# A change to a kernel

A Trainium2 kernel in Tile for eight cores. Each change is traced through the code before it is run; then its result is given, and at the end why.

## The inputs

From the reference program:

~~~python
D_MODEL = 1024
BATCH = 1
SEQ = 256
DEPTH = 1
CHUNK = 64
N_META = 16
CONV_CH = D_MODEL
CONV_WIDTH = 31
FOX_HEADS = 16
FOX_HEAD_DIM = 64
FOX_WIDTH = FOX_HEADS * FOX_HEAD_DIM
Q_BLOCK = 128
N_EXPERTS = 32
TOP_K = 4
D_EXPERT = D_MODEL
SWIGLU_ALPHA = 1.702
SWIGLU_LIMIT = 7.0
MOE_BLOCK = 256
RMS_EPS = 1e-5
LN_EPS = 1e-5
FORGET_BIAS_INIT = 3.0
OFF_GLU = 0
OFF_Q = OFF_GLU + 2 * CONV_CH
OFF_K = OFF_Q + FOX_WIDTH
OFF_V = OFF_K + FOX_WIDTH
OFF_F = OFF_V + FOX_WIDTH
OFF_GA = OFF_F + FOX_HEADS
OFF_GB = OFF_GA + D_MODEL
IN_COLS = OFF_GB + D_MODEL
kernel_name = 'hybrid_conv_fox_moe_streaming_block'
_drawn_inputs = setup_float32
def setup_float32(seed: int = 0) -> dict:
    key = jax.random.key(0)
    ks = jax.random.split(key, 24)
    f32 = jnp.float32
    nrm = lambda k, shape, s: jax.random.normal(k, shape, f32) * s
    b_in = nrm(ks[4], (DEPTH, IN_COLS), 0.02).at[:, OFF_F:OFF_GA].add(FORGET_BIAS_INIT)
    return {
        'x': nrm(ks[0], (BATCH, SEQ, D_MODEL), 1.0),
        'meta_tokens': nrm(ks[1], (N_META, D_MODEL), 1.0),
        'attn_norm_g': 1.0 + nrm(ks[2], (DEPTH, D_MODEL), 0.05),
        'w_in': nrm(ks[3], (DEPTH, D_MODEL, IN_COLS), D_MODEL ** -0.5),
        'b_in': b_in,
        'conv_w': nrm(ks[5], (DEPTH, CONV_WIDTH, CONV_CH), CONV_WIDTH ** -0.5),
        'conv_b': nrm(ks[6], (DEPTH, CONV_CH), 0.02),
        'conv_ln_g': 1.0 + nrm(ks[7], (DEPTH, CONV_CH), 0.05),
        'conv_ln_b': nrm(ks[8], (DEPTH, CONV_CH), 0.02),
        'w_conv_out': nrm(ks[9], (DEPTH, CONV_CH, D_MODEL), CONV_CH ** -0.5),
        'w_attn_out': nrm(ks[10], (DEPTH, FOX_WIDTH, D_MODEL), FOX_WIDTH ** -0.5),
        'w_mix_out': nrm(ks[11], (DEPTH, D_MODEL, D_MODEL), D_MODEL ** -0.5),
        'ffn_norm_g': 1.0 + nrm(ks[12], (DEPTH, D_MODEL), 0.05),
        'router_w': nrm(ks[13], (DEPTH, D_MODEL, N_EXPERTS), D_MODEL ** -0.5),
        'router_b': nrm(ks[14], (DEPTH, N_EXPERTS), 0.01),
        'w_gu': nrm(ks[15], (DEPTH, N_EXPERTS, D_MODEL, 2 * D_EXPERT), D_MODEL ** -0.5),
        'b_gu': nrm(ks[16], (DEPTH, N_EXPERTS, 2 * D_EXPERT), 0.01),
        'w_down': nrm(ks[17], (DEPTH, N_EXPERTS, D_EXPERT, D_MODEL), D_EXPERT ** -0.5),
        'b_down': nrm(ks[18], (DEPTH, N_EXPERTS, D_MODEL), 0.01),
        'final_norm_g': 1.0 + nrm(ks[19], (D_MODEL,), 0.05),
    }
def setup_float32(seed=0):
    import zlib
    import numpy as np
    out = dict(_drawn_inputs(seed))
    spreads = {}
    factors = {'b_gu': 8.0, 'b_down': 8.0}
    for name, (base, spread) in spreads.items():
        noise = np.random.default_rng([zlib.crc32(name.encode()), seed]).standard_normal(out[name].shape)
        drawn = base * np.exp(spread * noise) if base else spread * noise
        out[name] = __import__('jax').numpy.asarray(drawn.astype(out[name].dtype))
    for name, factor in factors.items():
        out[name] = (out[name] * factor).astype(out[name].dtype)
    return out
def setup_inputs():
    return {k: jnp.asarray(v).astype(jnp.bfloat16) for k, v in setup_float32(0).items()}
~~~

## The kernel

This version passes the check below. Parts that the changes do not touch are left out, as marked.

~~~python
import contextlib
import concourse.bass as bass
from concourse import mybir
BF = mybir.dt.bfloat16
F32 = mybir.dt.float32
OP = mybir.AluOpType
AF = mybir.ActivationFunctionType
AXL = mybir.AxisListType
GROUP = [list(range(8))]
AX = ("core_a", "core_b", "hbm")
CAP = 64
NE = 4
def input_shard_spec():
    return {
        "w_gu": (None, AX, None, None),
        "w_down": (None, AX, None, None),
        "b_gu": (None, AX, None),
        "b_down": (None, AX, None),
        "conv_w": (None, None, AX),
        "conv_b": (None, AX),
        "conv_ln_g": (None, AX),
        "conv_ln_b": (None, AX),
# ... lines 23 to 26 left out
def kernel(tc, ins, outs):
# ... lines 28 to 30 left out
    with es:
        const = es.enter_context(tc.tile_pool(name="const", bufs=1))
        wp = es.enter_context(tc.tile_pool(name="wp", bufs=8))
# ... lines 34 to 36 left out
        early = mid.enter_context(tc.tile_pool(name="early", bufs=1))
        xt = early.tile([128, 2, 1024], BF, name="xt")
        mt = early.tile([16, 1024], BF, name="mt")
        weights = [[wp.tile([128, 8, 1024], BF, name="wt") for _ in range(3)]]
# ... lines 41 to 44 left out
        rowa = early.tile([39, 128], BF, name="rowa")
        rowb = early.tile([10, 128], BF, name="rowb")
# ... lines 47 to 50 left out
        wf = early.tile([128, 8, 4], BF, name="wf")
        bf4 = early.tile([4, 1], BF, name="bf4")
        wgrp = {}
        chain = []
        DEPTH = 4
        def sload(out, in_, throttle=True):
            d = nc.sync.dma_start(out=out, in_=in_)
            if throttle and len(chain) >= DEPTH:
                tc.add_manual_dep(d.ins, chain[-DEPTH].ins.name, mybir.DependencyInfo(mybir.DependencyClass.Sync, mybir.DependencyReason.DATA), reason="dma depth")
            chain.append(d)
        def wcols(name, off, throttle=True):
            w = early.tile([128, 8, 128], BF, name="w_" + name, tag="wg", bufs=5)
            for hf in range(2):
                sload(w[:, 4 * hf:4 * hf + 4, :], win[:, 4 * hf:4 * hf + 4, bass.ds(sp_pid * 128 + off, 128)], throttle)
            wgrp[name] = w
        wcols("b", 1024, False)
        wcols("a", 0, False)
        wcols("k", 3072, False)
        nc.sync.dma_start(out=rowb[0:5, :], in_=b_in[0, 0:5120].rearrange("(g c) -> g c", c=1024)[:, bass.ds(sp_pid * 128, 128)])
        nc.sync.dma_start(out=rowb[5:7, :], in_=b_in[0, 5136:7184].rearrange("(g c) -> g c", c=1024)[:, bass.ds(sp_pid * 128, 128)])
# ... lines 71 to 75 left out
        wco = const.tile([128, 8, 128], BF, name="wco")
        wao = const.tile([128, 8, 128], BF, name="wao")
# ... lines 78 to 80 left out
        wmix = const.tile([128, 1024], BF, name="wmix")
# ... lines 82 to 85 left out
        xo = const.tile([128, 256], BF, name="xo")
        for c in range(4):
            smalls.append((xo[32 * c:32 * c + 32, :], ins["x"][0].rearrange("(t r) n -> t r n", t=2)[:, bass.ds(sp_pid * 16, 16), c * 256:c * 256 + 256]))
        fg = const.tile([128, 256], BF, name="fg")
        ng = const.tile([128, 256], BF, name="ng")
        rw = const.tile([128, 8, 32], BF, name="rw")
        rbb = const.tile([32, 32], BF, name="rbb")
        bgg = const.tile([8, NE, 128], BF, name="bgg")
        bgu = const.tile([8, NE, 128], BF, name="bgu")
        bdn = const.tile([NE, 1024], BF, name="bdn")
        smalls.append((rw[:].rearrange("p (c h) e -> p c (h e)", h=2), ins["router_w"][0].rearrange("(c p h) e -> p c (h e)", c=4, h=2)))
        smalls.append((rbb[:], ins["router_b"][0].unsqueeze(0).to_broadcast([32, 32])))
        smalls.append((fg[:], ins["ffn_norm_g"][0].rearrange("(c n) -> c n", c=4).unsqueeze(1).to_broadcast([4, 32, 256])))
        smalls.append((bgg[:], ins["b_gu"][0][:, 0:1024].rearrange("e (j p) -> j e p", p=128)))
        smalls.append((bgu[:], ins["b_gu"][0][:, 1024:2048].rearrange("e (j p) -> j e p", p=128)))
        smalls.append((bdn[:], ins["b_down"][0]))
        smalls.append((ng[:], ins["final_norm_g"].rearrange("(c n) -> c n", c=4).unsqueeze(1).to_broadcast([4, 32, 256])))
        def wload(out, in_, throttle):
            sload(out, in_, throttle)
            if smalls and len(chain) % 2:
                o, i = smalls.pop(0)
                nc.sync.dma_start(out=o, in_=i)
        def load_expert(e, tiles, load, k0=0):
            for k in range(k0, 8):
                load(tiles[0][:, k, :], ins["w_gu"][0, e, k * 128:(k + 1) * 128, 0:1024])
            for k in range(8):
                load(tiles[1][:, k, :], ins["w_gu"][0, e, k * 128:(k + 1) * 128, 1024:2048])
            wdv = ins["w_down"][0, e].rearrange("(k p) c -> p k c", p=128)
            for c in range(4):
                for hf in range(2):
                    load(tiles[2][:, 2 * c + hf, :].rearrange("p (k n) -> p k n", k=4), wdv[:, 4 * hf:4 * hf + 4, c * 256:c * 256 + 256])
        for e in range(NE):
            if e > 0:
                weights.append([wp.tile([128, 8, 1024], BF, name="wt") for _ in range(3)])
            load_expert(e, weights[e], lambda o, i: wload(o, i, e < 3), 1 if e == 0 else 0)
        warm = const.tile([128, 2], F32, name="warm")
        nc.vector.memset(warm[:], 0.0)
        ident = const.tile([128, 128], BF, name="ident")
        gp.memset(ident[:], 1.0)
        gp.affine_select(out=ident[:], in_=ident[:], pattern=[[-1, 128]], compare_op=OP.is_equal, fill=0.0, base=0, channel_multiplier=1)
        onesf = const.tile([128, 128], F32, name="onesf")
        nc.vector.memset(onesf[:], 1.0)
        mhalf = const.tile([128, 3], F32, name="mhalf")
        nc.vector.memset(mhalf[:], -0.5)
        identf = const.tile([128, 128], F32, name="identf")
        gp.tensor_copy(identf[:], ident[:])
        cmask = const.tile([128, 128], BF, name="cmask")
        gp.memset(cmask[:], 0.0)
        gp.affine_select(out=cmask[:], in_=cmask[:], pattern=[[-1, 128]], compare_op=OP.is_ge, fill=-1.0e30, base=0, channel_multiplier=1)
        selh = early.tile([4, 2, 128], BF, name="selh")
        msk = early.tile([4, 2], F32, name="msk")
# ... lines 137 to 139 left out
        lnw = const.tile([128, 1], BF, name="lnw")
        gp.memset(lnw[:], 1.0 / 1024)
        ones4 = early.tile([4, 272], F32, name="ones4")
# ... lines 143 to 145 left out
        ps = mid.enter_context(tc.tile_pool(name="ps", bufs=2, space=bass.MemoryType.PSUM))
        BA, BB, BQ, BK, BV, BGA, BGB, CB, LG, LB = range(10)
        ET = mybir.EngineType
        order = tc.manual_schedule(engines={ET.PE, ET.Activation, ET.DVE})
        order.__enter__()
        V, A, T = nc.vector, nc.scalar, nc.tensor
        A.activation(warm[:, 0:1], warm[:, 1:2], AF.Exp)
        pra = ps.tile([128, 39], BF, name="tr")
        T.transpose(pra[:], rowa[:], ident[0:39, 0:39])
        cola = const.tile([128, 8], F32, name="cola")
        V.tensor_copy(cola[:], pra[:, 0:8])
        hcw = early.tile([128, 31], F32, name="hcw")
        V.tensor_scalar(out=hcw[:], in0=pra[:, 8:39], scalar1=0.5, scalar2=None, op0=OP.mult)
        diag = early.tile([128, 31, 128], BF, name="diag")
        def diags(a, b):
            for w in range(a, b):
                V.tensor_scalar(out=diag[:, w, :], in0=ident[:], scalar1=hcw[:, w:w + 1], scalar2=None, op0=OP.mult)
        ssq = early.tile([128, 3], F32, name="ssq")
        gp.memset(ssq[:], 1.0)
        sqj = early.tile([128, 1024], BF, name="sqj")
        sqk = early.tile([128, 1024], BF, name="sqk", tag="dg")
        xnT = early.tile([128, 8, 272], BF, name="xnT")
        diags(0, 10)
        A.activation(sqj[:], xt[:, 0, :], AF.Square, scale=1.0 / 32, accum_out=ssq[:, 0:1])
        for k in range(8):
            pt = ps.tile([128, 272], BF, name="tr" if k % 4 < 2 else "sc")
# ... lines 172 to 181 left out
        rst = early.tile([128, 3], F32, name="rst")
        V.tensor_scalar(out=ssq[:], in0=ssq[:], scalar1=1e-5, scalar2=None, op0=OP.add)
        gp.tensor_tensor(out=rst[:], in0=ssq[:], in1=mhalf[:, 0:3], op=OP.pow)
        rbc = early.tile([128, 272], F32, name="rbc")
        def mm8(name, lo=0):
            w = wgrp[name]
            p = ps.tile([128, 272], F32, name="mm")
            for k in range(8):
                T.matmul(p[:, 0:272 - lo], w[:, k, :], xnT[:, k, lo:272], start=(k == 0), stop=(k == 7))
            return p
        def scaled(name, p, lo=0):
            o = early.tile([128, 272], F32, name="o_" + name, tag="o", bufs=3)
            V.tensor_tensor(out=o[:, 0:272 - lo], in0=p[:, 0:272 - lo], in1=rbc[:, lo:272], op=OP.mult)
            return o
        pb = mm8("b")
        prow = ps.tile([128, 10], BF, name="tr")
        T.transpose(prow[:], rowb[:], ident[0:10, 0:10])
        diags(10, 14)
        colv = const.tile([128, 10], F32, name="colv")
        V.tensor_copy(colv[:], prow[:])
        half = const.tile([128, 10], F32, name="half")
        V.tensor_scalar(out=half[:], in0=colv[:], scalar1=0.5, scalar2=None, op0=OP.mult)
        dgr = early.tile([128, 272], F32, name="dgr")
# ... lines 205 to 208 left out
        prb = ps.tile([128, 272], F32, name="tr")
        T.matmul(prb[:, 0:16], onesf[0:16, :], dgr[0:16, 0:16], start=True, stop=True)
        T.matmul(prb[:, 16:272], onesf[:], dgr[:, 16:272], start=True, stop=True)
        A.copy(rbc[:], prb[:])
        diags(14, 24)
        ob = scaled("b", pb)
        sgb = early.tile([128, 272], F32, name="sgb")
# ... lines 216 to 218 left out
        glu = early.tile([128, 286], BF, name="glu")
# ... lines 220 to 222 left out
        pf = ps.tile([128, 272], F32, name="mm")
        for k in range(8):
            T.matmul(pf[0:4, :], wf[:, k, :], xnT[:, k, :], start=(k == 0), stop=(k == 7))
        pc = ps.tile([128, 256], F32, name="acc")
# ... lines 227 to 229 left out
        bff = early.tile([4, 1], F32, name="bff")
        gp.tensor_copy(bff[:], bf4[:])
        zf = early.tile([4, 272], F32, name="zf")
        V.tensor_tensor(out=zf[:], in0=pf[0:4, :], in1=rbc[0:4, :], op=OP.mult)
        V.tensor_scalar(out=zf[:], in0=zf[:], scalar1=bff[:], scalar2=None, op0=OP.add)
        za = early.tile([4, 272], F32, name="za")
# ... lines 236 to 239 left out
        ub = early.tile([128, 256], BF, name="ub")
        V.tensor_scalar(out=ub[:], in0=pc[:], scalar1=colv[:, CB:CB + 1], scalar2=None, op0=OP.add)
        usq = early.tile([128, 256], BF, name="usq")
# ... lines 243 to 245 left out
        pst = ps.tile([128, 4], F32, name="tr")
        for t in range(2):
            T.matmul(pst[:, t:t + 1], ub[:, t * 128:t * 128 + 128], lnw[:], start=True, stop=True)
        for t in range(2):
            T.matmul(pst[:, 2 + t:3 + t], usq[:, t * 128:t * 128 + 128], lnw[:], start=True, stop=True)
        stl = early.tile([128, 4], F32, name="stl")
        V.tensor_copy(stl[:], pst[:])
        stall = const.tile([128, 8, 4], F32, name="stall")
# ... lines 254 to 258 left out
        u = early.tile([128, 256], F32, name="u")
        kT = early.tile([128, 272], BF, name="kT")
# ... lines 261 to 263 left out
        qT = early.tile([128, 256], BF, name="qT")
# ... lines 265 to 268 left out
        chi = early.tile([4, 272], BF, name="chi")
# ... lines 270 to 273 left out
        ck = early.tile([4, 272], BF, name="ck")
        V.scalar_tensor_tensor(out=ck[:], in0=chi[:], scalar=msk[:, 0:1], in1=clo[:], op0=OP.mult, op1=OP.add)
        V.tensor_scalar(out=u[:], in0=pc[:], scalar1=colv[:, CB:CB + 1], scalar2=None, op0=OP.add)
        mx = early.tile([128, 4], F32, name="mx")
        sm = early.tile([128, 4], F32, name="sm")
        pT_A = early.tile([128, 2, 256], BF, name="pT_A")
        pT_M = early.tile([16, 2, 256], BF, name="pT_M")
        pT_B = early.tile([128, 2, 128], BF, name="pT_B")
        sps, prs = [], []
        def scores(i):
            qt, h = i // 2, i % 2
            nk = 144 + 128 * qt
            sp = ps.tile([128, 272], F32, name="sc")
            hs = slice(64 * h, 64 * h + 64)
            T.matmul(sp[:, 0:nk], qT[hs, qt * 128:qt * 128 + 128], kT[hs, 0:nk], start=True, stop=False)
            T.matmul(sp[:, 0:nk], selh[:, h, :], ck[:, 0:nk], start=False, stop=False)
            T.matmul(sp[:, nk - 128:nk], ident[:], cmask[:], start=False, stop=True)
            V.reduce_max(mx[:, i:i + 1], sp[:, 0:nk], axis=AXL.X)
            V.tensor_scalar(out=mx[:, i:i + 1], in0=mx[:, i:i + 1], scalar1=-0.125, scalar2=None, op0=OP.mult)
            p = early.tile([128, 272], BF, name="P%d" % i)
            A.activation(p[:, 0:nk], sp[:, 0:nk], AF.Exp, bias=mx[:, i:i + 1], scale=0.125, accum_out=sm[:, i:i + 1])
            prs.append(p)
        def normalise(i):
            nk = 144 + 128 * (i // 2)
            p = prs[i]
            V.reciprocal(sm[:, i:i + 1], sm[:, i:i + 1])
            V.tensor_scalar(out=p[:, 0:nk], in0=p[:, 0:nk], scalar1=sm[:, i:i + 1], scalar2=None, op0=OP.mult)
# ... lines 301 to 303 left out
        for i, (lo, n) in enumerate(((0, 16), (16, 128), (144, 128))):
            pv = ps.tile([128, 272], F32, name="mm")
            for k in range(8):
                T.matmul(pv[0:n, 0:128], xnT[:, k, lo:lo + n], wgrp["v"][:, k, :], start=(k == 0), stop=(k == 7))
            v = early.tile([128, 128], BF, name="v%d" % i)
            A.mul(v[0:n, :], pv[0:n, 0:128], rst[0:n, (2, 0, 1)[i]:(2, 0, 1)[i] + 1])
            vt.append(v)
        st = early.tile([128, 4], F32, name="st")
        V.reduce_sum(st[:], stall[:].rearrange("p r s -> p s r"), axis=AXL.X)
        msq = early.tile([128, 2], F32, name="msq")
        V.tensor_tensor(out=msq[:], in0=st[:, 0:2], in1=st[:, 0:2], op=OP.mult)
        V.tensor_tensor(out=msq[:], in0=st[:, 2:4], in1=msq[:], op=OP.subtract)
        rn = early.tile([128, 4], F32, name="rn")
# ... lines 317 to 322 left out
        dg = early.tile([128, 4, 128], F32, name="dg")
# ... lines 324 to 326 left out
        tA = ps.tile([128, 2, 256], BF, name="tr")
        tM = ps.tile([16, 2, 256], BF, name="tr")
        tB = ps.tile([128, 2, 128], BF, name="mm")
        def ptrans(i):
            qt, h = i // 2, i % 2
            qs = slice(qt * 128, qt * 128 + 128)
            T.transpose(tM[:, h, qs], prs[i][:, 0:16], ident[:])
            T.transpose(tA[:, h, qs], prs[i][:, 16:144], ident[:])
            if qt == 1:
                T.transpose(tB[:, h, :], prs[i][:, 144:272], ident[:])
        ptrans(0)
        ptrans(1)
        plb = ps.tile([128, 2, 256], F32, name="acc")
        T.matmul(plb[:].rearrange("p a b -> p (a b)"), onesf[:], dg[:].rearrange("p a b -> p (a b)"), start=True, stop=True)
        normalise(2)
        normalise(3)
        V.tensor_tensor(out=u[:], in0=u[:], in1=plb[:, 0, :], op=OP.mult)
        V.tensor_tensor(out=u[:], in0=u[:], in1=plb[:, 1, :], op=OP.add)
        lth = early.tile([128, 256], F32, name="lth", tag="sgb")
        A.activation(lth[:], u[:], AF.Tanh, bias=half[:, LB:LB + 1], scale=half[:, LG:LG + 1])
        z = early.tile([128, 256], F32, name="z")
        V.tensor_scalar(out=z[:], in0=u[:], scalar1=colv[:, LG:LG + 1], scalar2=colv[:, LB:LB + 1], op0=OP.mult, op1=OP.add)
        sl = early.tile([128, 256], BF, name="sl")
        V.scalar_tensor_tensor(out=sl[:], in0=lth[:], scalar=1.0, in1=z[:], op0=OP.add, op1=OP.mult)
        sall = const.tile([128, 8, 256], BF, name="sall")
        aall = const.tile([128, 8, 256], BF, name="aall")
        def agc(dst, src, nm):
            with tc.collective(replica_groups=GROUP, shared_outs=[dst[:]], sems=1, stream=nm) as cc:
                (r,) = cc.sems
                n = cc.remote_dma_broadcast_einops(dst[:], src[:], remote_sem=r, repeat="R p f -> S p R f")
                cc.wait_inc(r, n, acquire=[dst[:]])
# ... lines 358 to 363 left out
        po = ps.tile([128, 256], F32, name="acc")
        for h in range(2):
            hs = slice(64 * h, 64 * h + 64)
            T.matmul(po[hs, :], vt[1][:, hs], pT_A[:, h, :], start=True, stop=False)
            T.matmul(po[hs, 128:256], vt[2][:, hs], pT_B[:, h, :], start=False, stop=False)
            T.matmul(po[hs, :], vt[0][0:16, hs], pT_M[:, h, :], start=False, stop=True)
        at = early.tile([128, 256], BF, name="at")
        V.tensor_scalar(out=at[:], in0=po[:], scalar1=colv[:, BV:BV + 1], scalar2=None, op0=OP.add)
        agc(aall, at, "a")
        tg = []
        for i, nm in enumerate(("ga", "gb")):
            og = scaled(nm, mm8(nm, lo=16), lo=16)
            g = const.tile([128, 256], F32, name="t" + nm)
            A.activation(g[:], og[:, 0:256], AF.Tanh, bias=half[:, BGA + i:BGA + i + 1], scale=0.5)
            tg.append(g)
        order.__exit__(None, None, None)
        mid.close()
        mid = contextlib.ExitStack()
        late = mid.enter_context(tc.tile_pool(name="late", bufs=1, reuse_waits="tile"))
        ps = mid.enter_context(tc.tile_pool(name="ps2", bufs=1, space=bass.MemoryType.PSUM, reuse_waits="tile"))
        ut = late.tile([128, 128], BF, name="ut")
        gp.memset(ut[:], 1.0)
        gp.affine_select(out=ut[:], in_=ut[:], pattern=[[1, 128]], compare_op=OP.is_gt, fill=0.0, base=0, channel_multiplier=-1)
        ones = late.tile([128, 128], BF, name="ones")
        gp.memset(ones[:], 1.0)
        iota = late.tile([128, CAP], F32, name="iota")
        gp.iota(iota[:], pattern=[[1, CAP]], base=1, channel_multiplier=0, allow_small_or_imprecise_dtypes=True)
        b4 = late.tile([128, 4, 32], F32, name="b4")
        for c in range(1, 4):
            gp.tensor_tensor(out=b4[:, 0, :], in0=(identf[:, 0:32] if c == 1 else b4[:, 0, :]), in1=identf[:, 32 * c:32 * c + 32], op=OP.add)
        gp.tensor_copy(b4[:, 1:4, :], b4[:, 0:1, :].to_broadcast([128, 3, 32]))
        b4f = b4[:].rearrange("p a b -> p (a b)")
        sum32 = late.tile([128, 2, 32], BF, name="sum32")
        gp.memset(sum32[:], 0.0)
        for t in range(2):
            gp.tensor_tensor(out=sum32[:, t, 16 * t:16 * t + 16], in0=b4[:, 0, 0:16], in1=b4[:, 0, 16:32], op=OP.add)
        rwf = late.tile([128, 8, 32], F32, name="rwf")
        gp.tensor_copy(rwf[:], rw[:])
        pA = ps.tile([128, 256], F32, name="b0")
        for k in range(8):
            nc.tensor.matmul(pA[:], wco[:, k, :], sall[:, k, :], start=(k == 0), stop=(k == 7))
        m1 = late.tile([128, 256], F32, name="m1")
        nc.vector.scalar_tensor_tensor(out=m1[:], in0=tg[0][:], scalar=1.0, in1=pA[:], op0=OP.add, op1=OP.mult)
        pB = ps.tile([128, 256], F32, name="b1")
        for k in range(8):
            nc.tensor.matmul(pB[:], wao[:, k, :], aall[:, k, :], start=(k == 0), stop=(k == 7))
        m2 = late.tile([128, 256], F32, name="m2")
        nc.vector.scalar_tensor_tensor(out=m2[:], in0=tg[1][:], scalar=1.0, in1=pB[:], op0=OP.add, op1=OP.mult)
        mg = late.tile([128, 256], BF, name="mg")
        nc.vector.scalar_tensor_tensor(out=mg[:], in0=m1[:], scalar=0.5, in1=m2[:], op0=OP.mult, op1=OP.add)
        def a2a(dst, srcs, stream):
            with tc.collective(replica_groups=GROUP, shared_outs=[dst[:]], sems=1, stream=stream) as cc:
                (r,) = cc.sems
                n = 0
                for t in range(2):
                    n += cc.remote_dma_broadcast_einops(dst[:, t, :], srcs[t][:], remote_sem=r, rearrange="R (S p) n -> S (R p) n", sizes={"S": 8})
                cc.wait_inc(r, n, acquire=[dst[:]])
        def ag(dst, src, stream):
            with tc.collective(replica_groups=GROUP, shared_outs=[dst[:]], sems=1, stream=stream) as cc:
                (r,) = cc.sems
                n = 0
                for c in range(4):
                    n += cc.remote_dma_broadcast_einops(dst[:, :, c, :], src[32 * c:32 * c + 32, :], remote_sem=r, repeat="R (t p) n -> S (R p) t n", sizes={"t": 2})
                cc.wait_inc(r, n, acquire=[dst[:]])
        def gather_sum(p, src):
            for t in range(2):
                for c in range(4):
                    nc.tensor.matmul(p[32 * c:32 * c + 32, :], sum32[:, t, :], src[:, t, c * 256:c * 256 + 256], start=False, stop=(t == 1), tile_position=(0, 32 * c), skip_group_check=True)
        def tok_rstd(src, tag):
            junk = late.tile([128, 256], BF, name="junk")
            sq = late.tile([128, 1], F32, name="sq" + tag)
            nc.scalar.activation(junk[:], src, AF.Square, scale=1.0 / 32, accum_out=sq[:])
            pr = ps.tile([128, 1], F32, name="b3")
            nc.tensor.matmul(pr[:], b4f, sq[:], start=True, stop=True)
            rs = late.tile([128, 1], F32, name="rs" + tag)
            nc.vector.tensor_scalar(out=sq[:], in0=pr[:], scalar1=1e-5, scalar2=None, op0=OP.add)
            gp.tensor_tensor(out=rs[:], in0=sq[:], in1=mhalf[:, 0:1], op=OP.pow)
            return rs
        mixps = []
        for t in range(2):
            mixp = late.tile([128, 1024], BF, name="mixp%d" % t)
            for hh in range(2):
                pm = ps.tile([128, 512], F32, name="b%d" % (4 + 2 * t + hh))
                nc.tensor.matmul(pm[:], mg[:, t * 128:t * 128 + 128], wmix[:, hh * 512:hh * 512 + 512], start=True, stop=True)
                if hh == 0:
                    nc.vector.tensor_scalar(out=mixp[:, 0:512], in0=pm[:], scalar1=0.5, scalar2=None, op0=OP.mult)
                else:
                    nc.scalar.mul(mixp[:, 512:1024], pm[:], 0.5)
            mixps.append(mixp)
        mixr = late.tile([128, 2, 1024], BF, name="mixr")
        a2a(mixr, mixps, "m")
        ph = ps.tile([128, 256], F32, name="b2")
        nc.tensor.matmul(ph[:], ident[:], xo[:], start=True, stop=False, skip_group_check=True)
        gather_sum(ph, mixr)
        rs = tok_rstd(ph[:], "h")
        h2f = late.tile([128, 256], F32, name="h2f")
        nc.vector.tensor_tensor(out=h2f[:], in0=ph[:], in1=fg[:], op=OP.mult)
        hn = late.tile([128, 256], BF, name="hn")
        nc.vector.tensor_scalar(out=hn[:], in0=h2f[:], scalar1=rs[:], scalar2=None, op0=OP.mult)
        hnall = late.tile([128, 2, 4, 256], BF, name="hnall")
        ag(hnall, hn, "h")
        h2 = late.tile([128, 256], F32, name="h2")
        nc.scalar.copy(h2[:], ph[:])
        pht = ps.tile([128, 2, 128], F32, name="b0")
        for hh in range(2):
            nc.tensor.transpose(pht[:, hh, :], h2f[:].rearrange("p (n h) -> p h n", h=2)[:, hh, :], identf[:])
        hT = late.tile([128, 2, 4, 32], F32, name="hT")
        nc.vector.tensor_copy(hT[:].rearrange("p a c b -> p (a c b)"), pht[:].rearrange("p a b -> p (a b)"))
        plg = ps.tile([32, 32], F32, name="b1")
        for hh in range(2):
            for c in range(4):
                nc.tensor.matmul(plg[:], hT[:, hh, c, :], rwf[:, c * 2 + hh, :], start=(hh + c == 0), stop=(hh == 1 and c == 3))
        lg = late.tile([32, 32], F32, name="lg")
        nc.vector.scalar_tensor_tensor(out=lg[:], in0=plg[:], scalar=rs[0:32, :], in1=rbb[:], op0=OP.mult, op1=OP.add)
        m8 = late.tile([32, 8], F32, name="m8")
        nc.vector.max(m8[:], lg[:])
        nm = late.tile([32, 1], F32, name="nm")
        nc.vector.tensor_scalar(out=nm[:], in0=m8[:, 0:1], scalar1=-1.0, scalar2=None, op0=OP.mult)
        ex = late.tile([32, 32], F32, name="ex")
        nc.scalar.activation(ex[:], lg[:], AF.Exp, bias=nm[:])
        gs = late.tile([32, 1], F32, name="gs")
        gt = late.tile([32, 32], F32, name="gt")
# ... lines 486 to 488 left out
        gl = late.tile([128, 2, NE], F32, name="gl")
# ... lines 490 to 493 left out
                n += cc.remote_dma_broadcast_einops(gl[:, t, :], gt[16 * t:16 * t + 16, :], remote_sem=r, rearrange="R p (S e) -> S (R p) e", sizes={"S": 8})
            cc.wait_inc(r, n, acquire=[gl[:]])
        order = tc.manual_schedule(engines={ET.PE, ET.Activation, ET.DVE})
        order.__enter__()
        mk = late.tile([128, 2, NE], BF, name="mk")
        V.tensor_scalar(out=mk[:], in0=gl[:], scalar1=0.0, scalar2=None, op0=OP.is_gt)
        pp = ps.tile([128, 3, NE], F32, name="b1")
        T.matmul(pp[:, 0, :], ut[:], mk[:, 0, :], start=True, stop=True)
        T.matmul(pp[:, 1, :], ut[:], mk[:, 1, :], start=True, stop=False)
        T.matmul(pp[:, 1, :], ones[:], mk[:, 0, :], start=False, stop=True)
        T.matmul(pp[:, 2, :], ones[:], mk[:, 0, :], start=True, stop=False)
        T.matmul(pp[:, 2, :], ones[:], mk[:, 1, :], start=False, stop=True)
        pos = late.tile([128, 2, NE], F32, name="pos")
        V.scalar_tensor_tensor(out=pos[:], in0=pp[:, 0:2, :], scalar=1.0, in1=mk[:], op0=OP.add, op1=OP.mult)
        glb = late.tile([128, 2, NE], BF, name="glb")
        gp.tensor_copy(glb[:], gl[:])
        gh = late.tile([128, 2, NE], F32, name="gh")
        gp.tensor_scalar(out=gh[:], in0=gl[:], scalar1=0.5, scalar2=None, op0=OP.mult)
        def bc(ap, n):
            return ap.unsqueeze(3).to_broadcast([128, 2, n, CAP])
        def one_hot(S, es, eng):
            n = len(es)
            eng.tensor_tensor(out=S[:], in0=iota[:].unsqueeze(1).unsqueeze(1).to_broadcast([128, 2, n, CAP]), in1=bc(pos[:, :, es[0]:es[0] + n], n), op=OP.is_equal)
        def gather(S, n, xe, banks):
            per = 2 if n > 1 else 8
            for kk in range(8 // per):
                pgx = ps.tile([128, per, n * CAP], F32, name=banks[kk])
                for j in range(per):
                    k = kk * per + j
                    for t in range(2):
                        T.matmul(pgx[:, j, :], hnall[:, t, k // 2, (k % 2) * 128:(k % 2) * 128 + 128], S[:, t].rearrange("p e c -> p (e c)"), start=(t == 0), stop=(t == 1))
                if kk % 2 == 0:
                    V.tensor_copy(xe[kk][:], pgx[:])
                else:
                    A.copy(xe[kk][:], pgx[:])
        def combine_matrix(GT, S, es, eng, bank, s0=0):
            n = len(es)
            G2 = late.tile([128, 2, n, 2, CAP], BF, name="G2")
            for d in range(2):
                eng.tensor_tensor(out=G2[:, :, :, d, :], in0=S[:, :, es[0] - s0:es[0] - s0 + n, :], in1=bc(gh[:, :, es[0]:es[0] + n], n), op=OP.mult)
            pgt = ps.tile([2 * CAP, 2, n, 128], BF, name=bank)
            for t in range(2):
                for i in range(n):
                    T.transpose(pgt[:, t, i, :], G2[:, t, i].rearrange("p d c -> p (d c)"), ident[:])
            A.copy(GT[:, :, 0:n, :], pgt[:])
        pbt = ps.tile([128, 2, NE, 8], BF, name="b0")
        for i, b in enumerate((bgg, bgu)):
            for e in range(NE):
                T.transpose(pbt[:, i, e, :], b[:, e, :], ident[0:8, 0:8])
        bT = late.tile([128, 2, NE, 8], F32, name="bT")
        A.copy(bT[:], pbt[:])
        S = late.tile([128, 2, NE, CAP], BF, name="S")
        one_hot(S, range(NE), V)
        xe = [late.tile([128, 2, NE * CAP], BF, name="xe%d" % kk) for kk in range(4)]
        gather(S, NE, xe, ["b4", "b5", "b6", "b7"])
        mcnt = late.tile([1, 1], F32, name="mcnt")
        V.reduce_max(mcnt[:], pp[0:1, 2, :], axis=AXL.X)
        over = late.tile([1, 1], mybir.dt.int32, name="over")
        V.tensor_scalar(out=over[:], in0=mcnt[:], scalar1=float(CAP), scalar2=None, op0=OP.is_gt)
        def up_half(e, w, x, bank, mid=None):
            p = ps.tile([128, 8, CAP], F32, name=bank)
            for k in range(8):
                for j in range(8):
                    T.matmul(p[:, j, :], w[:, k, j * 128:j * 128 + 128], x(k), start=(k == 0 and j == 0), stop=(k == 7), skip_group_check=True)
                if mid and k == 3:
                    mid()
            return p
        def biased(p, gu, e, name):
            o = late.tile([128, 8, CAP], BF, name=name)
            V.tensor_tensor(out=o[:], in0=p[:], in1=bT[:, gu, e, :].unsqueeze(2).to_broadcast([128, 8, CAP]), op=OP.add)
            return o
        def act_gate(pg, e):
            g = biased(pg, 0, e, "g")
            V.tensor_scalar(out=g[:], in0=g[:], scalar1=7.0, scalar2=None, op0=OP.min)
            tt = late.tile([128, 8, CAP], BF, name="tt")
            A.activation(tt[:], g[:], AF.Tanh, scale=0.851)
            h = late.tile([128, 8, CAP], BF, name="h", bufs=2)
            V.scalar_tensor_tensor(out=h[:], in0=tt[:], scalar=1.0, in1=g[:], op0=OP.add, op1=OP.mult)
            return h
        def act_up(pu, h, e):
            uu = biased(pu, 1, e, "uu")
            V.tensor_scalar(out=uu[:], in0=uu[:], scalar1=7.0, scalar2=-7.0, op0=OP.min, op1=OP.max)
            act = late.tile([128, 8, CAP], BF, name="act", bufs=3)
            V.scalar_tensor_tensor(out=act[:], in0=uu[:], scalar=1.0, in1=h[:], op0=OP.add, op1=OP.mult)
            return act
        def down(pyc, act, wd, c, ks):
            for k in ks:
                d = k % 2
                T.matmul(pyc[CAP * d:CAP * d + CAP, :], act[:, k, :], wd[:, 2 * c + k // 4, (k % 4) * 256:(k % 4) * 256 + 256], start=(k < 2), stop=(k >= 6), skip_group_check=True)
        def down_all(act, wd, tag, banks):
            ys = []
            for hh in range(2):
                py = ps.tile([2 * CAP, 2, 256], F32, name=banks[hh])
                for c in range(2):
                    down(py[:, c, :], act, wd, 2 * hh + c, range(8))
                y = late.tile([2 * CAP, 512], BF, name="y%s%d" % (tag, hh))
                A.copy(y[:], py[:].rearrange("p a b -> p (a b)"))
                ys.append(y)
            return ys
        def xs(e):
            return lambda k: xe[k // 2][:, k % 2, e * CAP:e * CAP + CAP]
        def down_pair(act2, wd2, banks):
            ys = []
            for hh in range(2):
                py = ps.tile([2 * CAP, 2, 256], F32, name=banks[hh])
                for c in range(2):
                    for k in range(8):
                        for d in range(2):
                            T.matmul(py[CAP * d:CAP * d + CAP, c, :], act2[d][:, k, :], wd2[d][:, 2 * (2 * hh + c) + k // 4, (k % 4) * 256:(k % 4) * 256 + 256], start=(k == 0), stop=(k == 7), skip_group_check=True)
                y = late.tile([2 * CAP, 512], BF, name="yp%d" % hh)
                A.copy(y[:], py[:].rearrange("p a b -> p (a b)"))
                ys.append(y)
            return ys
        GT = late.tile([2 * CAP, 2, 2, 128], BF, name="GT")
        GP = late.tile([2 * CAP, 2, 128], BF, name="GP")
        accs = {}
        def combine(t, e, GTv, ys):
            for hh in range(2):
                if (t, hh) not in accs:
                    accs[t, hh] = ps.tile([128, 512], F32, name=("b6", "b7", "b0", "b1")[2 * t + hh])
                    T.matmul(accs[t, hh][:], glT[:, t, :], bdn[:, hh * 512:hh * 512 + 512], start=True, stop=False, skip_group_check=True)
                T.matmul(accs[t, hh][:], GTv, ys[hh][:], start=False, stop=False, skip_group_check=True)
        acts = []
        for e in range(2):
            h = act_gate(up_half(e, weights[e][0], xs(e), "b%d" % (2 * e)), e)
            acts.append(act_up(up_half(e, weights[e][1], xs(e), "b%d" % (2 * e + 1)), h, e))
        Gp = late.tile([128, 2, 2, CAP], BF, name="Gp")
        gp.tensor_tensor(out=Gp[:], in0=S[:, :, 0:2, :], in1=bc(gh[:, :, 0:2], 2), op=OP.mult)
        pgp = ps.tile([2 * CAP, 2, 128], BF, name="b7")
        for t in range(2):
            T.transpose(pgp[:, t, :], Gp[:, t].rearrange("p e c -> p (e c)"), ident[:])
        A.copy(GP[:], pgp[:])
        combine_matrix(GT, S, [2, 3], gp, "b6")
        pgl = ps.tile([NE, 2, 128], BF, name="b7")
        for t in range(2):
            T.transpose(pgl[:, t, :], glb[:, t, :], ident[:])
        glT = late.tile([NE, 2, 128], BF, name="glT")
        A.copy(glT[:], pgl[:])
        h = act_gate(up_half(2, weights[2][0], xs(2), "b0"), 2)
        yp = down_pair(acts, [weights[0][2], weights[1][2]], ["b4", "b5"])
        act2 = act_up(up_half(2, weights[2][1], xs(2), "b1"), h, 2)
        combine(0, 0, GP[:, 0, :], yp)
        def middle():
            y2 = down_all(act2, weights[2][2], "2", ["b4", "b5"])
            combine(1, 0, GP[:, 1, :], yp)
            for t in range(2):
                combine(t, 2, GT[:, t, 0, :], y2)
        h3 = act_gate(up_half(3, weights[3][0], xs(3), "b2", middle), 3)
        if False:
            wx = [wp.tile([128, 8, 1024], BF, name="wt") for _ in range(3)]
            Sx = late.tile([128, 2, 1, CAP], BF, name="Sx")
            xx = late.tile([128, 8, CAP], BF, name="xx")
            GTx = late.tile([2 * CAP, 2, 1, 128], BF, name="GTx")
            posx = late.tile([128, 2, NE], F32, name="posx")
            flag = nc.values_load(over[0:1, 0:1], min_val=0, max_val=1)
            with tc.If(flag > 0):
                for b in range(1, 256 // CAP):
                    V.tensor_scalar(out=posx[:], in0=pos[:], scalar1=-float(b * CAP), scalar2=None, op0=OP.add)
                    for e in range(NE):
                        load_expert(e, wx, lambda o, i: nc.sync.dma_start(out=o, in_=i))
                        V.tensor_tensor(out=Sx[:], in0=iota[:].unsqueeze(1).unsqueeze(1).to_broadcast([128, 2, 1, CAP]), in1=bc(posx[:, :, e:e + 1], 1), op=OP.is_equal)
                        gather(Sx, 1, [xx], ["b4"])
                        combine_matrix(GTx, Sx, [e], V, "b5", e)
                        h = act_gate(up_half(e, wx[0], lambda k: xx[:, k, :], "b3"), e)
                        ax = act_up(up_half(e, wx[1], lambda k: xx[:, k, :], "b4"), h, e)
                        yx = down_all(ax, wx[2], "x", ["b3", "b5"])
                        for t in range(2):
                            for hh in range(2):
                                T.matmul(accs[t, hh][:], GTx[:, t, 0, :], yx[hh][:], start=False, stop=False, skip_group_check=True)
        e = NE - 1
        act3 = act_up(up_half(e, weights[e][1], xs(e), "b3"), h3, e)
        pz = ps.tile([128, 256], F32, name="b2")
        T.matmul(pz[:], identf[:], h2[:], start=True, stop=False, skip_group_check=True)
        moeps = []
        def combine_chunk(c, y):
            mo = late.tile([128, 2, 256], BF, name="moep%d" % c)
            for t in range(2):
                av = accs[t, c // 2][:, (c % 2) * 256:(c % 2) * 256 + 256]
                T.matmul(av, GT[:, t, 1, :], y[:], start=False, stop=True, skip_group_check=True)
                if t == 0:
                    V.tensor_copy(mo[:, t, :], av)
                else:
                    A.copy(mo[:, t, :], av)
            moeps.append(mo)
        ylast = None
        for c in range(4):
            py = ps.tile([2 * CAP, 256], F32, name="b%d" % (4 + c % 2))
            down(py[:], act3, weights[e][2], c, range(4))
            if ylast is not None:
                combine_chunk(c - 1, ylast)
            down(py[:], act3, weights[e][2], c, range(4, 8))
            ylast = late.tile([2 * CAP, 256], BF, name="ysl%d" % c)
            A.copy(ylast[:], py[:])
        combine_chunk(3, ylast)
        moer = late.tile([128, 2, 1024], BF, name="moer", tag="mixr")
        with tc.collective(replica_groups=GROUP, shared_outs=[moer[:]], sems=1, stream="m2") as cc:
            (r,) = cc.sems
            n = 0
            for c in range(4):
                n += cc.remote_dma_broadcast_einops(moer[:, :, c * 256:c * 256 + 256], moeps[c][:], remote_sem=r, rearrange="R (S p) t n -> S (R p) t n", sizes={"S": 8})
            cc.wait_inc(r, n, acquire=[moer[:]])
        gather_sum(pz, moer)
        yo = late.tile([128, 256], BF, name="yo")
        V.tensor_tensor(out=yo[:], in0=pz[:], in1=ng[:], op=OP.mult)
        yall = late.tile([128, 2, 4, 256], BF, name="yall", tag="hnall")
        ag(yall, yo, "y")
        rs = tok_rstd(pz[:], "y")
        rsa = late.tile([128, 2], F32, name="rsa")
        with tc.collective(replica_groups=GROUP, shared_outs=[rsa[:]], sems=1, stream="z") as cc:
            (r,) = cc.sems
            n = cc.remote_dma_broadcast_einops(rsa[:], rs[0:32, :], remote_sem=r, repeat="R (t p) f -> S (R p) (t f)", sizes={"t": 2})
            cc.wait_inc(r, n, acquire=[rsa[:]])
        for t in range(2):
            yt = late.tile([128, 1024], BF, name="yt%d" % t)
            V.tensor_scalar(out=yt[:], in0=yall[:, t, :, :].rearrange("p c n -> p (c n)"), scalar1=rsa[:, t:t + 1], scalar2=None, op0=OP.mult)
            (nc.sync if t == 0 else nc.scalar).dma_start(out=out[0, t * 128:t * 128 + 128, :], in_=yt[:])
        order.__exit__(None, None, None)
        mid.close()
~~~

## The check

Each version is built for the chip and then run in the instruction-level simulator with its race detector on. The run must end, and the outputs must be finite and agree with the reference within bounds. A version can fail by a data race, a semaphore race, a deadlock, NaN or inf, wrong values, a read of memory that it has not written, or a refusal by the build. The simulator fills memory that was never written with NaN and refuses most reads of bytes that still belong to an earlier tile. Tile gives a tile its slot at its first write; tiles of one tag take their slots in the order in which the code first writes them, while other ready work may be reordered; a deadlock over slots is found when the kernel is built.

## Change 1, to the kernel above

~~~diff
--- before.py
+++ after.py
@@ -402,12 +402,12 @@
         pA = ps.tile([128, 256], F32, name="b0")
         for k in range(8):
             nc.tensor.matmul(pA[:], wco[:, k, :], sall[:, k, :], start=(k == 0), stop=(k == 7))
-        m1 = late.tile([128, 256], F32, name="m1")
+        m1 = late.tile([128, 256], F32, name="m1", tag="g")
         nc.vector.scalar_tensor_tensor(out=m1[:], in0=tg[0][:], scalar=1.0, in1=pA[:], op0=OP.add, op1=OP.mult)
         pB = ps.tile([128, 256], F32, name="b1")
         for k in range(8):
             nc.tensor.matmul(pB[:], wao[:, k, :], aall[:, k, :], start=(k == 0), stop=(k == 7))
-        m2 = late.tile([128, 256], F32, name="m2")
+        m2 = late.tile([128, 256], F32, name="m2", tag="uu")
         nc.vector.scalar_tensor_tensor(out=m2[:], in0=tg[1][:], scalar=1.0, in1=pB[:], op0=OP.add, op1=OP.mult)
         mg = late.tile([128, 256], BF, name="mg")
         nc.vector.scalar_tensor_tensor(out=mg[:], in0=m1[:], scalar=0.5, in1=m2[:], op0=OP.mult, op1=OP.add)
@@ -509,6 +509,13 @@
         gp.tensor_copy(glb[:], gl[:])
         gh = late.tile([128, 2, NE], F32, name="gh")
         gp.tensor_scalar(out=gh[:], in0=gl[:], scalar1=0.5, scalar2=None, op0=OP.mult)
+        cache = []
+        def new(pool, shape, dt, name, **kw):
+            if not cache:
+                return pool.tile(shape, dt, name=name, **kw)
+            if name not in cache[0]:
+                cache[0][name] = pool.tile(shape, dt, name=name, **kw)
+            return cache[0][name]
         def bc(ap, n):
             return ap.unsqueeze(3).to_broadcast([128, 2, n, CAP])
         def one_hot(S, es, eng):
@@ -517,7 +524,7 @@
         def gather(S, n, xe, banks):
             per = 2 if n > 1 else 8
             for kk in range(8 // per):
-                pgx = ps.tile([128, per, n * CAP], F32, name=banks[kk])
+                pgx = new(ps, [128, per, n * CAP], F32, name=banks[kk])
                 for j in range(per):
                     k = kk * per + j
                     for t in range(2):
@@ -528,10 +535,10 @@
                     A.copy(xe[kk][:], pgx[:])
         def combine_matrix(GT, S, es, eng, bank, s0=0):
             n = len(es)
-            G2 = late.tile([128, 2, n, 2, CAP], BF, name="G2")
+            G2 = new(late, [128, 2, n, 2, CAP], BF, name="G2")
             for d in range(2):
                 eng.tensor_tensor(out=G2[:, :, :, d, :], in0=S[:, :, es[0] - s0:es[0] - s0 + n, :], in1=bc(gh[:, :, es[0]:es[0] + n], n), op=OP.mult)
-            pgt = ps.tile([2 * CAP, 2, n, 128], BF, name=bank)
+            pgt = new(ps, [2 * CAP, 2, n, 128], BF, name=bank)
             for t in range(2):
                 for i in range(n):
                     T.transpose(pgt[:, t, i, :], G2[:, t, i].rearrange("p d c -> p (d c)"), ident[:])
@@ -551,7 +558,7 @@
         over = late.tile([1, 1], mybir.dt.int32, name="over")
         V.tensor_scalar(out=over[:], in0=mcnt[:], scalar1=float(CAP), scalar2=None, op0=OP.is_gt)
         def up_half(e, w, x, bank, mid=None):
-            p = ps.tile([128, 8, CAP], F32, name=bank)
+            p = new(ps, [128, 8, CAP], F32, name=bank)
             for k in range(8):
                 for j in range(8):
                     T.matmul(p[:, j, :], w[:, k, j * 128:j * 128 + 128], x(k), start=(k == 0 and j == 0), stop=(k == 7), skip_group_check=True)
@@ -559,21 +566,21 @@
                     mid()
             return p
         def biased(p, gu, e, name):
-            o = late.tile([128, 8, CAP], BF, name=name)
+            o = new(late, [128, 8, CAP], BF, name=name)
             V.tensor_tensor(out=o[:], in0=p[:], in1=bT[:, gu, e, :].unsqueeze(2).to_broadcast([128, 8, CAP]), op=OP.add)
             return o
         def act_gate(pg, e):
             g = biased(pg, 0, e, "g")
             V.tensor_scalar(out=g[:], in0=g[:], scalar1=7.0, scalar2=None, op0=OP.min)
-            tt = late.tile([128, 8, CAP], BF, name="tt")
+            tt = new(late, [128, 8, CAP], BF, name="tt")
             A.activation(tt[:], g[:], AF.Tanh, scale=0.851)
-            h = late.tile([128, 8, CAP], BF, name="h", bufs=2)
+            h = new(late, [128, 8, CAP], BF, name="h", bufs=2)
             V.scalar_tensor_tensor(out=h[:], in0=tt[:], scalar=1.0, in1=g[:], op0=OP.add, op1=OP.mult)
             return h
         def act_up(pu, h, e):
             uu = biased(pu, 1, e, "uu")
             V.tensor_scalar(out=uu[:], in0=uu[:], scalar1=7.0, scalar2=-7.0, op0=OP.min, op1=OP.max)
-            act = late.tile([128, 8, CAP], BF, name="act", bufs=3)
+            act = new(late, [128, 8, CAP], BF, name="act", bufs=3)
             V.scalar_tensor_tensor(out=act[:], in0=uu[:], scalar=1.0, in1=h[:], op0=OP.add, op1=OP.mult)
             return act
         def down(pyc, act, wd, c, ks):
@@ -583,10 +590,10 @@
         def down_all(act, wd, tag, banks):
             ys = []
             for hh in range(2):
-                py = ps.tile([2 * CAP, 2, 256], F32, name=banks[hh])
+                py = new(ps, [2 * CAP, 2, 256], F32, name=banks[hh])
                 for c in range(2):
                     down(py[:, c, :], act, wd, 2 * hh + c, range(8))
-                y = late.tile([2 * CAP, 512], BF, name="y%s%d" % (tag, hh))
+                y = new(late, [2 * CAP, 512], BF, name="y%s%d" % (tag, hh))
                 A.copy(y[:], py[:].rearrange("p a b -> p (a b)"))
                 ys.append(y)
             return ys
@@ -595,12 +602,12 @@
         def down_pair(act2, wd2, banks):
             ys = []
             for hh in range(2):
-                py = ps.tile([2 * CAP, 2, 256], F32, name=banks[hh])
+                py = new(ps, [2 * CAP, 2, 256], F32, name=banks[hh])
                 for c in range(2):
                     for k in range(8):
                         for d in range(2):
                             T.matmul(py[CAP * d:CAP * d + CAP, c, :], act2[d][:, k, :], wd2[d][:, 2 * (2 * hh + c) + k // 4, (k % 4) * 256:(k % 4) * 256 + 256], start=(k == 0), stop=(k == 7), skip_group_check=True)
-                y = late.tile([2 * CAP, 512], BF, name="yp%d" % hh)
+                y = new(late, [2 * CAP, 512], BF, name="yp%d" % hh)
                 A.copy(y[:], py[:].rearrange("p a b -> p (a b)"))
                 ys.append(y)
             return ys
@@ -639,7 +646,7 @@
             for t in range(2):
                 combine(t, 2, GT[:, t, 0, :], y2)
         h3 = act_gate(up_half(3, weights[3][0], xs(3), "b2", middle), 3)
-        if False:
+        if True:
             wx = [wp.tile([128, 8, 1024], BF, name="wt") for _ in range(3)]
             Sx = late.tile([128, 2, 1, CAP], BF, name="Sx")
             xx = late.tile([128, 8, CAP], BF, name="xx")
@@ -647,6 +654,7 @@
             posx = late.tile([128, 2, NE], F32, name="posx")
             flag = nc.values_load(over[0:1, 0:1], min_val=0, max_val=1)
             with tc.If(flag > 0):
+                cache.append({})
                 for b in range(1, 256 // CAP):
                     V.tensor_scalar(out=posx[:], in0=pos[:], scalar1=-float(b * CAP), scalar2=None, op0=OP.add)
                     for e in range(NE):
@@ -656,10 +664,11 @@
                         combine_matrix(GTx, Sx, [e], V, "b5", e)
                         h = act_gate(up_half(e, wx[0], lambda k: xx[:, k, :], "b3"), e)
                         ax = act_up(up_half(e, wx[1], lambda k: xx[:, k, :], "b4"), h, e)
-                        yx = down_all(ax, wx[2], "x", ["b3", "b5"])
+                        yx = down_all(ax, wx[2], "x", ["b2", "b2"])
                         for t in range(2):
                             for hh in range(2):
                                 T.matmul(accs[t, hh][:], GTx[:, t, 0, :], yx[hh][:], start=False, stop=False, skip_group_check=True)
+            cache.clear()
         e = NE - 1
         act3 = act_up(up_half(e, weights[e][1], xs(e), "b3"), h3, e)
         pz = ps.tile([128, 256], F32, name="b2")
@@ -704,7 +713,7 @@
             n = cc.remote_dma_broadcast_einops(rsa[:], rs[0:32, :], remote_sem=r, repeat="R (t p) f -> S (R p) (t f)", sizes={"t": 2})
             cc.wait_inc(r, n, acquire=[rsa[:]])
         for t in range(2):
-            yt = late.tile([128, 1024], BF, name="yt%d" % t)
+            yt = late.tile([128, 1024], BF, name="yt%d" % t, tag="mixp%d" % t)
             V.tensor_scalar(out=yt[:], in0=yall[:, t, :, :].rearrange("p c n -> p (c n)"), scalar1=rsa[:, t:t + 1], scalar2=None, op0=OP.mult)
             (nc.sync if t == 0 else nc.scalar).dma_start(out=out[0, t * 128:t * 128 + 128, :], in_=yt[:])
         order.__exit__(None, None, None)
~~~

### Trace

1. The diff in order.
 - `m1` takes tag "g" and `m2` takes tag "uu" (pool `late`).
 - `cache` and `new()` are added. They return a plain `pool.tile` while `cache` is empty, and otherwise one tile per name.
 - `pgx`, `G2`, `pgt`, `p` in `up_half`, `o` in `biased`, `tt`, `h`, `act`, and `py` and `y` in both down helpers go through `new`.
 - `if False` becomes `if True`. This brings in `wx` (tag "wt"), `Sx`, `xx`, `GTx`, `posx`, `flag` and the `tc.If` body.
 - `cache.append({})` opens the body and `cache.clear()` follows it.
 - `down_all` for the overflow uses "b2","b2" in place of "b3","b5".
 - `yt0` and `yt1` take tags "mixp0" and "mixp1".

2. Shared tag "g". `m1` is [128,256] F32, 1024 bytes; `g` is [128,8,64] BF, 1024 bytes, one slot. Is `m1` still wanted when `g` is written? Its only reader is the `mg` line, on DVE. `g` is first written by `biased` after the router, which depends on `mg` through two collectives. `m2` and `uu` behave the same way. Both close by data dependence and by Tile's release of the slot.

3. Tags "mixp0" and "mixp1". `mixp` is [128,1024] BF, as is `yt`. The last reader of `mixp` is the `a2a` send with stream "m". Could `yt` overwrite a send in flight? `yt` is a tracked later tile of the tag, so its first write waits for the release, which depends on all accessors, the send included. In code order `mixp` is also written first.

4. `new()` with `cache` empty. Calls before the `If` and after `cache.clear()` reach `pool.tile(shape, dt, name=name, **kw)`, the old call with the same name and `bufs`. `middle()` runs inside `up_half(3, ...)` before the block, so it sees an empty cache. `act3`'s `up_half` and `biased` come after the clear and get fresh tiles. No tile from the conditional leaks out.

5. Name collisions inside the body. The keys met in the first trip (b=1, e=0) are: "b4" from `gather` with `per=8`, `n*CAP=64`, so [128,8,64] F32; "G2" [128,2,1,2,64]; "b5" [128,2,1,128] BF; "b3" [128,8,64] F32 from the gate; "g", "tt", "h"; "b4" again from the up half, [128,8,64] F32, the same shape; "uu", "act"; "b2" [128,2,256] F32, twice; "yx0", "yx1". Does any key return a wrong shape or dtype? The old "b3","b5" would have returned an [128,8,64] tile and a BF tile to `down_all`; the new "b2","b2" does not. Every reuse of a key has the same shape.

6. Reuse of one tile within a trip. For "b4", `V.tensor_copy(xe[kk][:], pgx[:])` reads it before the up half writes it with `start` at k=0, j=0. For "b2", hh=0 is copied to `yx0` before hh=1 matmuls write it again. These are accesses to one tile, so Tile tracks WAR and RAW between engines. Middle trip (b=2, e=1) and last trip (b=3, e=3): the `yx` tiles are rewritten by ACT after the PE reads into `accs`, again tracked.

7. PSUM bits in the body. In `up_half` only k=0, j=0 clears, and per the Trainium skill's PSUM page that clears the bits of the whole bank on the written quadrants; j=1..7 then overwrite and k=1..7 add. In `gather` each j finishes t=0,1 before the next `start`. In `down`, k=0 clears partitions 0–63 and k=1 clears 64–127; c=1 clears the bits of finished c=0, but data stays. `accs` use `start=False` in b6, b7, b0, b1, none of which the body clears. The sums survive.

8. What is live across the block? Bank b2 held the gate half of expert 3; `h3` is made from it before the `If`, so b2 is free, and `pz` takes it only afterwards. b3 was expert 1's up half, consumed. b4 and b5 held `py` of `y2`, copied inside `middle()`. All four banks are free.

9. `h` has two slots. Written in order: e0, e1, e2, h3, then the overflow `h`. Does the overflow `h` evict `h3`, which `act3` still needs? With e2's and h3's tiles in the two slots, the new one waits on e2's, whose reader `act2` is done. Only one overflow tile exists, because of the cache, and `h3` is untouched. `act` has three slots: acts[0], acts[1], act2; the overflow one takes acts[0]'s after `down_pair`, and `act3` takes acts[1]'s. No cycle appears.

10. `wx` in "wt", eight slots. Twelve weight tiles precede. Tiles 12, 13, 14 can take slots of weight tiles that are read before the block. weights[3][1] and [3][2] stay in their slots for `act3`. Loads in trip 2 overwrite `wx` only after tracked matmul reads. All eight k slices of tiles 0 and 1 and all eight of tile 2 are written (`k0=0`), so nothing unwritten is read.

11. Space. Removed per partition: 1024+1024 for `m1`, `m2` and 2048+2048 for `yt`, in all 6144 bytes. Added: `Sx` 256, `xx` 1024, `GTx` 512, `posx` 32, `yx0` and `yx1` 2048, in all 3872. `late` shrinks, so room follows from the passing version.

12. Values if the branch is taken. `pos` is rank+1 for selected tokens and 0 otherwise; subtracting 64, 128, 192 leaves 1..64 for the overflow batch and non-positive for unselected ones, so `iota` from 1 matches the right tokens. `Sx` has one expert, hence `s0=e` gives index 0:1. `GTx[:, t, 0, :]` has both 64-row copies, matching the even and odd k halves of `yx`. If not taken, `accs` is as before, and no later line reads `Sx`, `xx`, `GTx` or `yx`.

13. The condition. `over` is int32, written 0 or 1 by DVE from `mcnt`, itself read from `pp` before b1 is reused. `values_load` reads it with bounds 0 and 1. The body has no collective, so cores may differ in taking it. New operands: `V.tensor_tensor` in `combine_matrix` and the one-hot read SBUF only; PSUM reads go to DVE and ACT, none to GpSimd. `load_expert` issues same-dtype DMAs from sync. No illegal operand is seen.

14. Weighing. The riskiest new access is the overflow `h` beside live `h3`; `cache[0][name]` restricts it to one further tile, which fits the second slot. Next is "b2" for both halves, closed by the tracked `A.copy` before the rewrite. What remains is the builder's treatment of slot waits inside an `If` under a manual schedule, where no printed line shows a fault. A pass is the forecast.

Verdict before the run: it passes the check (chance of passing: 77 in 100).

### Result

The version passed the check.

## Why change 1 passed

A near version deadlocked:

~~~text
concourse.bass_interp.DeadlockException: Deadlock detected!
Tile yall_4547 (needed by I-4549, InstRemoteDMABroadcastHostgenTriggerAnt from kernel.py::422) is waiting for a slot of tag 'hnall' of pool 'late' (bufs=1); all of that tag's slots are held by hnall_809.
Tile h_1702 (needed by I-1580, BassTileConditionalBlock from kernel.py::649) is waiting for a slot of tag 'h' (without tag= or offset=, a tile's tag is its name) of pool 'late' (bufs=2); only 1 of that tag's slots is held (by h_1557), but this control-flow block can't start until as many are free as its body uses.
If the tiles on a line above must be live at the same time, raise bufs= for their tag or give some of them another tag.
[cut]
~~~

From that version to this one (the hunks that bear on the fault; 7 others are left out):

~~~diff
--- before.py
+++ after.py
@@ -510,4 +510,11 @@
         gh = late.tile([128, 2, NE], F32, name="gh")
         gp.tensor_scalar(out=gh[:], in0=gl[:], scalar1=0.5, scalar2=None, op0=OP.mult)
+        cache = []
+        def new(pool, shape, dt, name, **kw):
+            if not cache:
+                return pool.tile(shape, dt, name=name, **kw)
+            if name not in cache[0]:
+                cache[0][name] = pool.tile(shape, dt, name=name, **kw)
+            return cache[0][name]
         def bc(ap, n):
             return ap.unsqueeze(3).to_broadcast([128, 2, n, CAP])
@@ -566,7 +573,7 @@
             g = biased(pg, 0, e, "g")
             V.tensor_scalar(out=g[:], in0=g[:], scalar1=7.0, scalar2=None, op0=OP.min)
-            tt = late.tile([128, 8, CAP], BF, name="tt")
+            tt = new(late, [128, 8, CAP], BF, name="tt")
             A.activation(tt[:], g[:], AF.Tanh, scale=0.851)
-            h = late.tile([128, 8, CAP], BF, name="h", bufs=2)
+            h = new(late, [128, 8, CAP], BF, name="h", bufs=2)
             V.scalar_tensor_tensor(out=h[:], in0=tt[:], scalar=1.0, in1=g[:], op0=OP.add, op1=OP.mult)
             return h
@@ -596,10 +603,10 @@
             ys = []
             for hh in range(2):
-                py = ps.tile([2 * CAP, 2, 256], F32, name=banks[hh])
+                py = new(ps, [2 * CAP, 2, 256], F32, name=banks[hh])
                 for c in range(2):
                     for k in range(8):
                         for d in range(2):
                             T.matmul(py[CAP * d:CAP * d + CAP, c, :], act2[d][:, k, :], wd2[d][:, 2 * (2 * hh + c) + k // 4, (k % 4) * 256:(k % 4) * 256 + 256], start=(k == 0), stop=(k == 7), skip_group_check=True)
-                y = late.tile([2 * CAP, 512], BF, name="yp%d" % hh)
+                y = new(late, [2 * CAP, 512], BF, name="yp%d" % hh)
                 A.copy(y[:], py[:].rearrange("p a b -> p (a b)"))
                 ys.append(y)
@@ -648,4 +655,5 @@
             flag = nc.values_load(over[0:1, 0:1], min_val=0, max_val=1)
             with tc.If(flag > 0):
+                cache.append({})
                 for b in range(1, 256 // CAP):
                     V.tensor_scalar(out=posx[:], in0=pos[:], scalar1=-float(b * CAP), scalar2=None, op0=OP.add)
~~~

The place where this could most easily break is tag "h", declared `bufs=2`. When the `If` is reached, `h3` is live until `act3`, so one slot at most is free for the body. The message states the deciding rule: the control-flow block "can't start until as many are free as its body uses".

In this version `cache.append({})` opens the body and `return cache[0][name]` hands back the one "h" tile for all 12 trips (b = 1 to 3, four experts). The body therefore asks for one slot, and one is free once `act2` has read the third `h`.

The near version made a new tile at each `act_gate` call. Its message shows `h_1702` needed by the block, with one slot held by `h_1557`; this is `h3`, since every earlier `h` is read before the block. Its reader `act3` comes after the join, so the second slot the body wanted never came free. The "hnall" line is downstream: the body's `gather` reads `hnall`, so the slot that `yall` wants is not released while the block cannot start.

Caching by name also forces one shape per key. "b3" and "b5" are already F32 [128,8,64] and BF [128,2,1,128] tiles in the body, so `down_all` moved to "b2", whose gate tile `h3` has consumed.

On a chip. No chip run of this version is shown, and a pass in the simulator leaves that open.

The trace in hindsight. The forecast was right. Step 9 decided it: "Only one overflow tile exists, because of the cache". It did not state that the block waits for all its slots at its start; step 14 left the builder's slot waits open, and the pass settles that for this schedule.

Step 7 holds too: `start=(k < 2)` in `down` clears the bits of each partition half once per column block, as the code shows.

Step 11 recounts: 6144 bytes removed, 256+1024+512+32+2048 = 3872 added. Whether the simulated inputs took the branch is not shown, so step 12's overflow values stay unconfirmed by the run.

To carry over. When a conditional body first writes tiles of a tag that is also live across the block, count the slots of that tag that the body uses against the slots left free at its start; one tile reused through the body asks for one slot.
